# A change to a kernel

A Trainium2 kernel in raw Bass. Each change is traced through the code before it is run; then its result is given, and at the end why.

## The inputs

From the reference program:

~~~python
D_MODEL = 1024
BATCH = 1
SEQ = 512
DEPTH = 2
DEC_BATCH = 8
DEC_SEQ = 16
PAST_LEN = 256
CHUNK = 64
Q_BLOCK = 128
N_A = DEPTH // 2
N_B = DEPTH - N_A
SB_HEADS = 16
SB_HEAD_DIM = D_MODEL // SB_HEADS
SB_WIDTH = SB_HEADS * SB_HEAD_DIM
DA_HEADS = 8
DA_HEAD_DIM = D_MODEL // (2 * DA_HEADS)
DA_V_DIM = 2 * DA_HEAD_DIM
DA_WIDTH = DA_HEADS * DA_V_DIM
DA_QK_WIDTH = DA_HEADS * 2 * DA_HEAD_DIM
ROT_DIM = DA_HEAD_DIM // 4
ROPE_THETA = 500000.0
NORM_EPS = 1e-6
MASK_VALUE = -1e30
kernel_name = "yoco_stickbreak_diffattn_stream_step"
_drawn_inputs = setup_inputs
def setup_inputs(seed: int = 0) -> dict:
    key = jax.random.key(seed)
    ks = jax.random.split(key, 32)
    f32 = jnp.float32
    D = D_MODEL
    sd = D ** -0.5
    def nrm(k, shape, s=1.0):
        return jax.random.normal(k, shape, f32) * s
    def gain(k, shape):
        return 1.0 + 0.05 * jax.random.normal(k, shape, f32)
    return {
        "x_prompt": nrm(ks[0], (BATCH, SEQ, D)),
        "x_sample": nrm(ks[1], (DEC_BATCH, DEC_SEQ, D)),
        "c_prompt": nrm(ks[2], (BATCH, D)),
        "c_sample": nrm(ks[3], (DEC_BATCH, D)),
        "cache_a_k": nrm(ks[4], (N_A, DEC_BATCH, PAST_LEN, SB_HEADS, SB_HEAD_DIM)),
        "cache_a_v": nrm(ks[5], (N_A, DEC_BATCH, PAST_LEN, SB_HEADS, SB_HEAD_DIM)),
        "cache_b_k": nrm(ks[6], (DEC_BATCH, PAST_LEN, DA_HEADS, 2, DA_HEAD_DIM)),
        "cache_b_v": nrm(ks[7], (DEC_BATCH, PAST_LEN, DA_HEADS, DA_V_DIM)),
        "ln_pre_a": gain(ks[8], (N_A, D)),
        "ln_post_a": gain(ks[9], (N_A, D)),
        "mod_w_a": nrm(ks[10], (N_A, D, 3 * D), sd),
        "mod_b_a": nrm(ks[11], (N_A, 3 * D), 0.02),
        "w_in_a": nrm(ks[12], (N_A, D, 4 * SB_WIDTH), sd),
        "w_out_a": nrm(ks[13], (N_A, SB_WIDTH, D), SB_WIDTH ** -0.5),
        "ln_kv": gain(ks[14], (D,)),
        "mod_w_kv": nrm(ks[15], (D, 2 * D), sd),
        "mod_b_kv": nrm(ks[16], (2 * D,), 0.02),
        "w_kv_b": nrm(ks[17], (D, DA_QK_WIDTH + DA_WIDTH), sd),
        "ln_pre_b": gain(ks[18], (N_B, D)),
        "ln_post_b": gain(ks[19], (N_B, D)),
        "mod_w_b": nrm(ks[20], (N_B, D, 3 * D), sd),
        "mod_b_b": nrm(ks[21], (N_B, 3 * D), 0.02),
        "w_in_b": nrm(ks[22], (N_B, D, DA_QK_WIDTH + DA_WIDTH), sd),
        "w_out_b": nrm(ks[23], (N_B, DA_WIDTH, D), DA_WIDTH ** -0.5),
        "lambda_q1": nrm(ks[24], (N_B, DA_HEAD_DIM), 0.1),
        "lambda_k1": nrm(ks[25], (N_B, DA_HEAD_DIM), 0.1),
        "lambda_q2": nrm(ks[26], (N_B, DA_HEAD_DIM), 0.1),
        "lambda_k2": nrm(ks[27], (N_B, DA_HEAD_DIM), 0.1),
        "subln_b": gain(ks[28], (N_B, DA_V_DIM)),
    }
def setup_inputs(seed=0):
    import zlib
    import numpy as np
    out = dict(_drawn_inputs(seed))
    spreads = {}
    factors = {'mod_b_kv': 2.701, 'lambda_q1': 5.746, 'lambda_k1': 8.0}
    for name, (base, spread) in spreads.items():
        noise = np.random.default_rng([zlib.crc32(name.encode()), seed]).standard_normal(out[name].shape)
        drawn = base * np.exp(spread * noise) if base else spread * noise
        out[name] = __import__('jax').numpy.asarray(drawn.astype(out[name].dtype))
    for name, factor in factors.items():
        out[name] = (out[name] * factor).astype(out[name].dtype)
    return out
~~~

## The kernel

This version passes the check below. Parts that the changes do not touch are left out, as marked.

~~~python
import math
from contextlib import ExitStack
import numpy as np
import concourse.bass as bass
from concourse import mybir
from concourse.alu_op_type import AluOpType as ALU
F32 = mybir.dt.float32
BF16 = mybir.dt.bfloat16
F32R = mybir.dt.float32r
ACT = mybir.ActivationFunctionType
AX = mybir.AxisListType
P = 128
# ... lines 13 to 16 left out
NSEQ = 8
NEW = 16
# ... lines 19 to 22 left out
KEYS = PAST + NEW
PAIRS = 8
# ... lines 25 to 33 left out
HEAD = 8
# ... lines 35 to 39 left out
def constant_table():
# ... lines 41 to 46 left out
    for s in range(NSEQ):
        t[p % 32 == 1 + s, C_EXS + NEW * s:C_EXS + NEW * (s + 1)] = 1.0
    inv = np.float32(500000.0) ** (-np.arange(0, ROT, 2, dtype=np.float32) / np.float32(ROT))
    for i in range(TT):
        pos = (P * i + p) if i < NT else PAST + p % NEW
# ... lines 52 to 54 left out
    comp = (p // NEW) % 2
    t[:, C_M0] = comp == 0
    t[:, C_M1] = comp == 1
    for g in range(2):
        t[p, C_PAIR + P * g + NEW * (4 * g + p // 32) + p % NEW] = 1.0
    return t
def mask_table():
    q, k = np.arange(P)[:, None], np.arange(P)[None, :]
    return np.concatenate([
        np.where(k < q, 0.0, NEG), np.where(k // HD <= q // HD, 0.0, NEG),
        np.where(np.arange(NEW)[None, :] < q % NEW, 0.0, NEG), np.eye(P)], axis=1).astype(np.float32)
def build(nc, i, o):
    ctx = ExitStack()
    with ctx:
# ... lines 69 to 78 left out
        X, RA, RB, RC, RD, KN = (region(20) for _ in range(6))
# ... lines 80 to 98 left out
        maskf = cut(RD, 16, n=3 * P + NEW)
        maskb = sb("maskb", [P, 2 * P + NEW + P], BF16)
        mask_sb, mask_da = maskb[:, 0:P], maskb[:, P:2 * P]
        mask_new, identb = maskb[:, 2 * P:2 * P + NEW], maskb[:, 2 * P + NEW:]
# ... lines 103 to 129 left out
        kbT, qbT, vb, kbn, qbn, obuf = feat(RA), feat(RB), tok(RD), tok(KN), tok(X), tok(X)
# ... lines 131 to 146 left out
        vcb = [halves(kbT, 4 * b) for b in range(2)]
        vnewb = [qbT[:, 2 * b:2 * b + 2, 0:SEQ] for b in range(2)]
        ktcb = [cut(KN, 8.5 * b, k=PAIRS, n=KEYS) for b in range(2)]
        qbb = cut(KN, 17, k=PAIRS, n=32)
        WTW = P + NEW
        swT = cut(KN, 18, k=3, n=WTW)
        gate0 = G[0][:, :, :].rearrange("p a n -> p (a n)")
        spr, cmat, osb = cut(gate0, 0, g=2, n=KEYS), cut(gate0, 3, g=2, n=P), cut(gate0, 4, b=4, n=2 * P)
        osq = qbT[:, 4:6, 0:SEQ]
# ... lines 156 to 178 left out
        o_rows, x_scratch = i["o_scratch"].rearrange("s q g j n -> s q (g j n)"), i["x_scratch"]
# ... lines 180 to 200 left out
        order = [0] * NF + [4, 5, 14, 15, 6, 7, 8, 9, 10, 11, 12, 13]
# ... lines 202 to 250 left out
        s_ghi, s_glo, s_g, s_gr = ([sem(f"g_{n}_{l}") for l in "ab"] for n in ("w_high", "w_low", "projected", "read"))
# ... lines 252 to 260 left out
        (d_kt, d_krA, d_krV, d_q, d_s, d_mx, d_nb, d_p, d_rc, d_rs, d_cm, d_wt, d_wtr, d_o, d_or) = (
# ... lines 262 to 264 left out
        d_k, d_v, d_vn, d_out = ([sem(f"d_{n}{b}") for b in range(2)] for n in ("k_in", "v_in", "vnew_in", "o_out"))
# ... lines 266 to 351 left out
        def h_columns(name):
            return slice(0, SEQ if name == "yb" else TOK)
        def split_behind(idx):
            return {1: (0,), 2: (1,), 3: (2,), 4: (3,), 6: (4,), 7: (5,), 8: (6,), 9: (7,)}.get(idx, ())
        tr_out = {"ka": kT, "qa": qT, "kb": kbT, "q1b": qbT}
# ... lines 357 to 370 left out
        def _(sp):
# ... lines 372 to 403 left out
                    .then_inc(s_x[t], 16)
            load_first(1)
            load_first(2)
            load(1)
            load_first(3)
            load(2)
            sp.wait_ge(s_macc, 2)
            load_first(4)
            sp.dma_start(const[:, C_EXP:C_N], i["consts"][:, C_EXP:C_N]).then_inc(s_const, 16)
            sp.dma_start(maskf, i["masks"]).then_inc(s_mask, 16)
            sp.dma_start(lamv, i["lam"].partition_broadcast(P)).then_inc(s_lam_in, 16)
            sp.dma_start(subs[:, :], i["subln_b"].rearrange("a (n b) -> (a n) b", b=1)).then_inc(s_lam_in, 16)
            load_batch(0)
            load(3)
            load_batch(1)
            sp.wait_ge(s_xh0, TT)
            for l, (bias, ln) in enumerate(((i["mod_b_a"], i["ln_post_a"]), (i["mod_b_b"], i["ln_post_b"]))):
                sp.dma_start(gvec[l][0], bias[0, 2 * D:3 * D].partition_broadcast(P)).then_inc(s_gb, 16)
                sp.dma_start(gvec[l][1], ln[0].partition_broadcast(P)).then_inc(s_gb, 16)
            for n in range(2, SL * YA):
                if n + 2 < SL * YA:
                    load(n + 2)
                if n - 1 in event_slots and n - 1 != event_slots[-1]:
                    e = event_slots.index(n - 1) + 1
                    load_batch(2 * e)
                    load_batch(2 * e + 1)
            def gates(l, slots, between):
                def one(p):
                    sp.dma_start(wraw[p % 2].rearrange("p (k n) -> p k n", k=KT), gcols[l][:, :, P * p:P * (p + 1)])\
                        .then_inc(s_gw[l][p % 2], 16)
                sp.wait_ge(s_wlo, slots - 1)
                one(0)
                sp.wait_ge(s_wlo, slots)
                one(1)
                for p in range(2, PAIRS):
                    sp.wait_ge(s_glo[l], HEAD + p - 1)
                    one(p)
                    between(p)
            def load_k(s, b):
                for k in range(PK):
                    sp.dma_start(kc[b][:, k], caches["ak"][s, :, k]).then_inc(c_k[b], 16)
            def next_k(s, b):
                sp.wait_ge(c_kt, s * 4 + (HEAD - 4))
                load_k(s, b)
            def load_v(s, b):
                sp.wait_ge(c_av, s + (HEAD - 1))
                for k in range(PK):
                    sp.dma_start(vc[b][:, k], caches["av"][s, :, k]).then_inc(c_v[b], 16)
                sp.dma_start(vnew[b][0:NEW, :], av_rows[s]).then_inc(c_vn[b], 16)
            def early_a(p):
                if p == 2:
                    sp.wait_ge(s_mu, BATCHES)
                    load_k(0, 0)
                elif p == 6:
                    sp.wait_ge(a_z, HEAD + 8 * 4)
                    load_k(1, 1)
            gates(0, SL * YA, early_a)
            sp.wait_ge(s_glo[0], HEAD + PAIRS)
            load(SL * YA)
            load(SL * YA + 1)
            sp.wait_ge(s_stored["av"], 32)
            sp.wait_ge(a_z, HEAD + 8 * PAIRS)
            load_v(0, 0)
            sp.wait_ge(a_av, HEAD + PAIRS)
            load_v(1, 1)
            next_k(2, 0)
            with sp.Fori(1, NSEQ // 2 - 1) as it:
                for b in range(2):
                    next_k(it * 2 + (b + 1), 1 - b)
                    load_v(it * 2 + b, b)
            next_k(NSEQ - 1, 1)
            load_v(NSEQ - 2, 0)
            load_v(NSEQ - 1, 1)
            sp.wait_ge(c_z, HEAD + 2 * NSEQ)
            sp.dma_start(x[:, 0:NT, :], i["x_prompt"].rearrange("b (t p) n -> p (b t) n", p=P)).then_inc(s_xr, 16)
            sp.dma_start(x[:, NT, :], i["x_sample"].rearrange("s q n -> (s q) n")).then_inc(s_xr, 16)
            for n in range(SL * YA + 2, SL * B0 + 2):
                load(n)
            for t in range(TT):
                sp.wait_ge(s_x2, t + 1)
# ... lines 484 to 496 stand in the diff
            def load_vb(s, b):
                sp.wait_ge(d_o, s + (HEAD - 1))
                for k in range(PK):
                    sp.dma_start(vcb[b][:, k], caches["bv"][s, :, k]).then_inc(d_v[b], 16)
                sp.dma_start(vnewb[b][0:NEW], bv_rows[s].rearrange("q (c n) -> q c n", c=2)).then_inc(d_vn[b], 16)
            def early_b(p):
                if p == 2:
                    sp.dma_start(kcb[1], caches["bk"][1]).then_inc(d_k[1], 16)
                elif p == 6:
                    sp.wait_ge(s_stored["bv"], 32)
                    sp.wait_ge(b_s, HEAD + NT * 4)
                    load_vb(0, 0)
            gates(1, SL * YB, early_b)
            sp.wait_ge(s_glo[1], HEAD + PAIRS)
            sp.dma_start(kcb[0], caches["bk"][0]).then_inc(d_k[0], 16)
            sp.wait_ge(b_s, HEAD + NT * PAIRS)
            load_vb(1, 1)
            load_kb(2, 0)
            for s in range(2, NSEQ - 1):
                load_kb(s + 1, (s + 1) % 2)
                load_vb(s, s % 2)
                if s == NSEQ - 2:
# ... lines 519 to 531 stand in the diff
            sp.wait_ge(s_tr, tr_of["og"][-1][0] + 1)
            sp.dma_start(x[:, :, :], x_scratch).then_inc(s_xr, 16)
            for n in range(SL * YB + 4, SL * len(chunks)):
                load(n)
            for t in range(TT):
                sp.wait_ge(s_x2, TT + t + 1)
                sp.dma_start(out_p["y"][:, t, :] if t < NT else out_s["y"], x[:, t, :]).then_inc(s_out, 16)
            sp.wait_ge(s_out, 16 * TT)
            sp.wait_ge(s_stored["bk"], 32)
        @block.gpsimd
        def _(pool):
            for s in (c_q, d_q):
                pool.sem_inc(s, HEAD)
            zeros = [0]
            def zero(a):
                zeros[0] += 1
                nc.gpsimd.memset(a, 0.0).then_inc(s_zero, 1)
                pool.wait_ge(s_zero, zeros[0])
            def store(name, src, ci):
                wait_chunk_read(pool, ci)
                pool.dma_start(out_p[name], src[:, 0:NT, :]).then_inc(s_stored[name], 16)
                pool.dma_start(out_s[name], src[:, NT, :]).then_inc(s_stored[name], 16)
            def stage_new(s, b, kt_src, q_src, kt_dst, q_dst, done, z_done):
                pool.wait_ge(z_done, s * 2 + HEAD)
                new = bass.ds(s * NEW + SEQ, NEW)
                copies = [(kt_dst[b][:, :, PAST:KEYS], kt_src[:, :, new]), (q_dst[0:HD, :, 0:NEW], q_src[0:HD, :, new]),
                          (q_dst[HD:P, :, NEW:32], q_src[HD:P, :, new])]
                for n, (dst, src) in enumerate(copies):
                    nc.gpsimd.tensor_copy(dst, src).then_inc(done, 1)
                    pool.wait_ge(done, s * 3 + (HEAD + n + 1))
            store("ak", knat, 3)
            store("av", v, 5)
            pool.wait_ge(a_t, HEAD + 8 * PAIRS)
            zero(qb)
            with pool.Fori(0, NSEQ // 2) as it:
                for b in range(2):
                    stage_new(it * 2 + b, b, kT, qT, ktc, qb, c_q, c_z)
            pool.wait_ge(s_rot, 1)
            store("bk", kbn, 9)
            store("bv", vb, 11)
            pool.wait_ge(s_tr, tr_of["kb"][-1][0] + 1)
            pool.wait_ge(s_stored["bk"], 32)
            zero(qbb)
# ... lines 575 to 587 stand in the diff
            act.wait_ge(s_c, 16)
            act.wait_ge(s_cz, 2)
            nc.scalar.activation(cT[:, :, 0:ROWS], cin, ACT.Silu).then_inc(s_silu_c, 1)
            def x_square(stage, dst, t):
                nc.scalar.activation(dst[:, t, :], x[:, t, :], ACT.Square,
                                     accum_out=ss[:, TT * stage + t:TT * stage + t + 1]).then_inc(s_ss, 1)
            def x_root(a, n):
                act.wait_ge(s_ss, n)
                nc.scalar.activation(ss[:, a:a + 1], ss[:, a:a + 1], ACT.Sqrt, bias=epsilon[:, :], scale=1.0 / D)\
                    .then_inc(s_sqrt, 1)
            def x_normed(dst, t):
                act.wait_ge(s_rstd, TT + t + 1)
                nc.scalar.activation(dst[:, t, :], x[:, t, :], ACT.Copy, scale=rstd[:, TT + t:TT + t + 1])\
                    .then_inc(s_xhA, 1)
            def w_high(n):
                if n >= SL * len(chunks):
                    return
                act.wait_ge(s_w[n % 2], 16 * (n // 2 + 1))
                if n >= 2:
                    wait_slot_used(act, n - 2)
                nc.scalar.activation(whl[:, n % 2, 0, :], wraw[n % 2], ACT.Copy).then_inc(s_whi, 1)
            def h_high(name, k):
                split_ready(act, name, k)
                n = h_columns(name)
                nc.scalar.activation(hhi[:, k, n], h_src[name][:, k, n], ACT.Copy).then_inc(s_hhi, 1)
            def y_root(layer, t):
                act.wait_ge(s_yv, layer * TT + t + 1)
                nc.scalar.activation(yvar[:, 2, t:t + 1], yvar[:, 1, t:t + 1], ACT.Sqrt).then_inc(s_ysr, 1)
            def y_square(ci, t):
                act.wait_ge(s_pj, TT * ci + t + 1)
                act.wait_ge(s_pjA, freed[ci, t][0][1] - 1)
                nc.scalar.activation(junk[t % 2], ps[t][:, :], ACT.Square, scale=D ** -0.5,
                                     accum_out=ysq[:, chunks[ci][2], t:t + 1]).then_inc(s_pjA, 1)
            def y_end(layer):
                for t in range(TT):
                    y_square((YA, YB)[layer] + 1, t)
                    if layer == 0 and t:
                        act.wait_ge(s_x2, t)
                        x_square(1, xh2, t - 1)
                    y_root(layer, t)
                    if layer == 0 and t:
                        x_root(TT + t - 1, TT + t)
                        if t - 1 in NORM_ACT:
                            x_normed(xh2, t - 1)
                if layer == 0:
                    act.wait_ge(s_x2, TT)
                    x_square(1, xh2, NT)
                    x_root(TT + NT, 2 * TT)
                    w_high(SL * B0)
            def read(ci):
                kind, c = chunks[ci][0], chunks[ci][2]
                if kind[0] == "y":
                    if c == 1:
                        return y_end(int(ci >= YB))
                    for t in range(TT):
                        y_square(ci, t)
                    return
                for t in range(TT):
                    for e, v_ in freed[ci, t]:
                        if e == "act":
                            act.wait_ge(s_pj, TT * ci + t + 1)
                            nc.scalar.activation(dst_of[kind][:, t, NC * (c % 2):NC * (c % 2 + 1)], ps[t][:, :],
                                                 ACT.Copy).then_inc(s_pjA, 1)
            def read_group(stage, idx, dst):
                n, grp = tr_of[stage][idx]
                if "act" in uses[n][0]:
                    act.wait_ge(s_tr, n + 1)
                    nc.scalar.activation(tr_dst(dst, grp), tr_bank(n, grp), ACT.Copy).then_inc(s_trA, 1)
            def g_high(l, p, b):
                act.wait_ge(s_gw[l][b], (p - b) * 8 + 16)
                act.wait_ge(s_g[l], p * 2 + (HEAD - 2))
                nc.scalar.activation(whl[:, b, 0, :], wraw[b], ACT.Copy).then_inc(s_ghi[l], 1)
            def stream(c0, c1, split=1, ahead=0, gates=None):
                for n in range(SL * c0, SL * c1):
                    if SL * c0 + split <= n + 1 < SL * c1 + ahead:
                        w_high(n + 1)
                    for stage, idx in beside_slot(n):
                        read_group(stage, idx, tr_out[stage])
                    if gates is not None and n == SL * c1 - 1:
                        wait_slot_used(act, n - 1)
# ... lines 668 to 703 left out
            def read_g(l, p, half):
                act.wait_ge(s_g[l], p * 2 + (HEAD + half + 1))
                nc.scalar.activation(gT[l][:, p, 320 * half:320 * (half + 1)], ps[7][:, 0:320], ACT.Copy).then_inc(s_gr[l], 1)
# ... lines 707 to 735 left out
            with act.Fori(0, PAIRS // 2 - 1) as it:
                for b in range(2):
                    pair_a(it * 2 + b, b, True)
# ... lines 739 to 754 left out
            def sample_a(s, b, more, silus=()):
                if more:
                    read_k(ktc, bank_a, c_kt, c_krA, s + 1)
                for g in range(2):
# ... lines 759 to 761 left out
                    nc.scalar.activation(sAT[0:NEW, g, 2, :], ps[4 + g][0:NEW, 2 * P:3 * P], ACT.Copy).then_inc(c_at, 1)
# ... lines 763 to 776 left out
            act.wait_ge(s_gr[0], HEAD + 2 * PAIRS)
# ... lines 778 to 783 left out
                h_high("ya", k - 1)
            h_high("ya", KT - 1)
            stream(YA, B0, split=2)
            modulate(hkv32)
            act.wait_ge(s_xs, 16 * TT)
            act.wait_ge(s_lam, 1)
            nc.scalar.activation(small[:, 2:4], small[:, 0:2], ACT.Exp).then_inc(s_lamx, 1)
            stream(B0, YB, 3, gates=1)
            act.wait_ge(s_stored["bk"], 32)
            def exps(p, u):
                w = P * (NT - u)
                act.wait_ge(b_nb, p * NT + (HEAD + u + 1))
                act.wait_ge(b_t, p * NT + (HEAD + u - 1))
                for c in range(2):
                    nc.scalar.activation(pr[:, u % 2, c, 0:w], ps[2 * (u % 2) + c][:, 0:w], ACT.Exp,
                                         bias=small[:, 16 + 4 * u + c:17 + 4 * u + c], scale=SCALE,
                                         accum_out=small[:, 32 + 4 * u + c:33 + 4 * u + c]).then_inc(b_p, 1)
            def read_wt(p, u):
                w = P * (NT - u)
                act.wait_ge(b_t, p * NT + (HEAD + u + 1))
                act.wait_ge(b_o, p * NT + (HEAD + u - 1))
                nc.scalar.activation(wT[:, u % 2, 0:w], ps[4 + u % 2][:, 0:w], ACT.Copy).then_inc(b_wt, 1)
            def read_o(p, u):
                act.wait_ge(b_o, p * NT + (HEAD + u + 1))
                nc.scalar.activation(obuf[:, NT - 1 - u, bass.ts(p, P)], ps[6][:, 0:P], ACT.Copy,
                                     scale=small[:, 34 + 4 * u:35 + 4 * u]).then_inc(b_or, 1)
            def pair_b(p, b, more):
                for u in range(NT):
                    if u < NT - 1:
                        exps(p, u + 1)
                    elif more:
                        exps(p + 1, 0)
                    read_wt(p, u)
                    if u:
                        read_o(p, u - 1)
                    if u == 1:
                        read_g(1, p, 0)
                        if more:
                            g_high(1, p + 1, 1 - b)
                if more:
                    read_o(p, NT - 1)
                read_g(1, p, 1)
            read_group("q2b", 0, qbT)
            exps(0, 0)
            for idx in range(1, len(HALVES[1])):
                read_group("q2b", idx, qbT)
            with act.Fori(0, PAIRS // 2 - 1) as it:
                for b in range(2):
                    pair_b(it * 2 + b, b, True)
            pair_b(PAIRS - 2, 0, True)
            pair_b(PAIRS - 1, 1, False)
            def exps_s(s):
                for g in range(2):
                    act.wait_ge(d_nb, s * 2 + (HEAD + g + 1))
                    act.wait_ge(d_wt, s + HEAD)
                    nc.scalar.activation(spr[:, g, :], ps[2 + g][:, 0:KEYS], ACT.Exp, bias=small[:, 18 + g:19 + g],
                                         scale=SCALE, accum_out=small[:, 20 + g:21 + g]).then_inc(d_p, 1)
            def squares(t):
                act.wait_ge(s_oss, t + HEAD)
                nc.scalar.activation(osq, obuf[:, t, :].rearrange("p (c n) -> p c n", c=2), ACT.Square).then_inc(s_osq, 1)
            def sample_b(s, b, more, tile=None, silus=()):
                if more:
                    read_k(ktcb, bank_b, d_kt, d_krA, s + 1)
                if s == NT + 1:
                    head_root(slice(0, NT * PAIRS), 1)
                if s == NSEQ - 2:
                    act.wait_ge(s_gr[1], HEAD + 2 * PAIRS)
                    w_high(SL * YB)
                act.wait_ge(d_wt, s + (HEAD + 1))
                act.wait_ge(d_o, s + HEAD)
                nc.scalar.activation(swT[:, 0:2, 0:P], ps[4][:, 0:2 * P].rearrange("p (k n) -> p k n", k=2), ACT.Copy)
                nc.scalar.activation(swT[0:NEW, 2, 0:P], ps[4][0:NEW, 2 * P:3 * P], ACT.Copy).then_inc(d_wtr, 1)
                if s == NT + 1:
                    nc.scalar.activation(small[:, 5:6], const[:, C_ID:C_ID + 1], ACT.Exp)
                if more:
                    exps_s(s + 1)
                if tile is not None:
                    squares(tile)
                for k in silus:
                    silu(1, k)
# ... lines 864 to 870 stand in the diff
                nc.scalar.activation(osum[:, columns], osum[:, columns], ACT.Sqrt).then_inc(s_osr, 1)
            act.wait_ge(b_t, HEAD + NT * PAIRS)
            read_k(ktcb, bank_b, d_kt, d_krA, 0)
            read_o(PAIRS - 1, NT - 1)
            exps_s(0)
            for s in range(NSEQ - 1):
                sample_b(s, s % 2, True, s if s < NT else None, (0,) if s == NSEQ - 2 else ())
            sample_b(NSEQ - 1, 1, False, silus=(1,))
            silu(1, 2)
            w_high(SL * YB + 1)
            silu(1, 3)
            h_high("yb", 1)
            silu(1, 4)
            h_high("yb", 2)
            for k in (5, 6, 7):
                silu(1, k)
            act.wait_ge(s_oin, 16)
            squares(NT)
            h_high("yb", 3)
            h_high("yb", 4)
            head_root(slice(NT * PAIRS, TT * PAIRS), 2)
            for k in (5, 6, 7):
                h_high("yb", k)
            for j in range(2):
                wait_group_read(act, "og", ("s", j))
                part = (slice(None), slice(4 * j, 4 * j + 4), slice(SEQ, TOK))
                nc.scalar.activation(hhi[part], gT[1][part], ACT.Copy).then_inc(s_hhs, 1)
            stream(YB, len(chunks), 2)
        @block.vector
        def _(dve):
            chain = [0]
            def link(ins):
                chain[0] += 1
                ins.then_inc(s_dve, 1)
                dve.wait_ge(s_dve, chain[0])
            for s in (a_ex, a_mul, a_or, c_ex, c_mul, c_od, c_krV, b_mx, b_nb, b_rc, b_c1, b_w, d_mx, d_nb, d_rc, d_rs,
                      d_cm, d_krV, s_oss, *s_glo):
                dve.sem_inc(s, HEAD)
            nc.vector.memset(cT[:, :, ROWS:32], 0.0).then_inc(s_cz, 1)
            nc.vector.memset(epsilon[:, :], EPS).then_inc(s_cz, 1)
            def inverse_root(a, pos=None):
                dve.wait_ge(s_sqrt, (a if pos is None else pos) + 1)
                nc.vector.reciprocal(rstd[:, a:a + 1], ss[:, a:a + 1]).then_inc(s_rstd, 1)
            def normed(stage, dst, t, done, pos=None):
                a = TT * stage + t
                dve.wait_ge(s_rstd, (a if pos is None else pos) + 1)
                nc.vector.tensor_scalar(dst[:, t, :], x[:, t, :], rstd[:, a:a + 1], None, ALU.mult).then_inc(done, 1)
            def read_partial(m):
                if m >= 2:
                    dve.wait_ge(s_mout, task_end[max(pos for pos in range(len(order)) if sum_of(pos) == m - 2)])
                if m < NF:
                    dve.wait_ge(s_macc, m + 1)
                    w = 2 * P * (PIECES[m][1] - PIECES[m][0])
                else:
                    dve.wait_ge(s_mu, SL * (m - NF + 1))
                    w = NC
                nc.vector.tensor_copy(msum(m)[:, 0:w], ps[5][:, 0:w]).then_inc(s_msum, 1)
            def finish_task(n):
                pos, r = tasks[n]
                group, _, c = mods[order[pos]]
                dve.wait_ge(s_mout, n + 1)
                if pos < NF:
                    k, w = slice(*PIECES[pos]), PIECES[pos][1] - PIECES[pos][0]
                    sh, sc = (mod_bank(n)[:, w * ROWS * a:w * ROWS * (a + 1)].rearrange("p (k r) -> p k r", k=w) for a in range(2))
                    b0, b1, ln = (t_[:, a, k].unsqueeze(2).to_broadcast([P, w, ROWS]) for t_, a in ((biasT, 0), (biasT, 1), (lnT, 0)))
                    scale = modT[:, 1, k, :]
                    link(nc.vector.tensor_tensor(scale, sc, b1, ALU.add))
                    link(nc.vector.tensor_scalar(scale, scale, 1.0, None, ALU.add))
                    link(nc.vector.tensor_tensor(scale, scale, ln, ALU.mult))
                    nc.vector.tensor_tensor(modT[:, 0, k, :], sh, b0, ALU.add).then_inc(s_mdone, 1)
                elif c < 4:
                    vi = {"a": 0, "kv": 2, "b": 4}[group] + c // 2
                    k = slice(4 * (c % 2), 4 * (c % 2) + 4)
                    dst = modT[:, vi, k, :]
                    bias = biasT[:, vi, k].unsqueeze(2).to_broadcast([P, 4, ROWS])
                    src = mod_bank(n)[:, 0:4 * ROWS].rearrange("p (k r) -> p k r", k=4)
                    if vi % 2 == 0:
                        nc.vector.tensor_tensor(dst, src, bias, ALU.add).then_inc(s_mdone, 1)
                    else:
                        link(nc.vector.tensor_tensor(dst, src, bias, ALU.add))
# ... lines 951 to 953 left out
                else:
                    layer = 0 if group == "a" else 1
                    half = slice(NC * (c - 4), NC * (c - 3))
# ... lines 957 to 1021 left out
            def g_low(l, p, b):
                dve.wait_ge(s_ghi[l], p + (HEAD + 1))
# ... lines 1024 to 1055 left out
            def sample_affine(dst, n, j, vs):
                k = slice(*PIECES[j]) if vs == 0 else slice(4 * j, 4 * (j + 1))
                w = k.stop - k.start
                d = dst[:, k, SEQ:TOK].rearrange("p k (s q) -> p k s q", s=NSEQ)
                src = ps[uses[n][1]][:, 0:P * w].rearrange("p (k s q) -> p k s q", k=w, q=NEW)
                sc, sh = (modT[:, vs + a, k, 1:ROWS].unsqueeze(3).to_broadcast([P, w, NSEQ, NEW]) for a in (1, 0))
# ... lines 1062 to 1172 left out
            def take_o(s):
                dve.wait_ge(c_ot, s + (HEAD + 1))
                for h in range(2):
                    rows = slice(HD * h, HD * (h + 1))
                    own = bank_a(("o", s, 0))[rows, 0:2 * P].rearrange("p (a n) -> p a n", a=PAIRS)[:, :, NEW * h:NEW * (h + 1)]
                    ins = nc.vector.tensor_copy(qT[rows, :, bass.ds(s * NEW + SEQ, NEW)], own)
# ... lines 1179 to 1273 left out
            read_group("q2b", 1, qbT)
            rotate_tile(NT)
            for idx in range(2, len(HALVES[1])):
                read_group("q2b", idx, qbT)
            maxes(0, 1)
            with dve.Fori(0, PAIRS // 2 - 1) as it:
                for b in range(2):
                    pair_b(it * 2 + b, b, True)
            pair_b(PAIRS - 2, 0, True)
            pair_b(PAIRS - 1, 1, False)
            def soft_s(s):
                for g in range(2):
                    dve.wait_ge(d_s, s * 2 + (HEAD + g + 1))
# ... lines 1287 to 1303 left out
            def head_variance(c0, c1):
                dve.wait_ge(s_oss, HEAD + c1)
                c = slice(PAIRS * c0, PAIRS * c1)
                nc.vector.tensor_scalar(osum[:, c], osum[:, c], 1.0 / P, EPS, ALU.mult, ALU.add).then_inc(s_ov, 1)
            def head_scale(n, c0, c1):
                c = slice(PAIRS * c0, PAIRS * c1)
# ... lines 1310 to 1323 left out
            for s in range(NSEQ):
                read_k(ktcb, bank_b, d_kt, d_krV, s)
# ... lines 1326 to 1356 left out
            for j in range(2):
                dve.wait_ge(s_hhs, j + 1)
                part = (slice(None), slice(4 * j, 4 * j + 4), slice(SEQ, TOK))
# ... lines 1360 to 1364 left out
        def _(pe):
            for s in (a_z, a_t, a_av, c_kt, c_z, c_t, c_av, c_ot, b_s, b_t, b_o, d_kt, d_s, d_wt, d_o, *s_g):
# ... lines 1367 to 1376 left out
            def second(n):
# ... lines 1378 to 1383 left out
                rows = slice(0, P) if pos < NF else slice(r0, r0 + HD)
# ... lines 1385 to 1437 left out
            def project(ci, name):
# ... lines 1439 to 1446 left out
                for k, t in steps:
# ... lines 1448 to 1469 left out
                    tt = slice(P * t, P * (t + 1))
# ... lines 1471 to 1497 left out
            def gate(l, p, b, n):
# ... lines 1499 to 1501 left out
                if kq == 0:
                    pe.wait_ge(s_gr[l], p * 2 + (HEAD + half))
                w = [whl[:, b, a, :].rearrange("p (k n) -> p k n", k=KT) for a in range(2)]
                for k in (2 * kq, 2 * kq + 1):
                    tt = slice(320 * half, 320 * (half + 1))
# ... lines 1507 to 1510 left out
            def scores_a(p, two):
                for u in (2 * two, 2 * two + 1):
                    h, q = UNITS[u]
                    rows, w = slice(HD * h, HD * (h + 1)), P * (q + 1)
# ... lines 1515 to 1598 left out
            def sample_a(s, b, more, first=False):
# ... lines 1600 to 1603 left out
                for g in range(2):
                    pe.wait_ge(c_mul, s * 2 + (HEAD + g + 1))
                    pe.wait_ge(c_at, s * 2 + (HEAD + g - 1))
                    for k in range(3):
                        w = P if k < 2 else NEW
# ... lines 1609 to 1615 left out
                for k in range(3):
                    w = P if k < 2 else NEW
                    for g in range(2):
                        if k == 0:
                            pe.wait_ge(c_at, s * 2 + (HEAD + g + 1))
                        for j in range(4):
                            pair = slice(P * (4 * g + j), P * (4 * g + j + 1))
                            v_ = vc[b][:, k, g, P * j:P * (j + 1)] if k < 2 else vnew[b][0:NEW, pair]
# ... lines 1624 to 1626 left out
            turn_k(kc, turned, bank_a, read_a, c_k, PK, c_kt, 0, gates_read=s_gr[0])
# ... lines 1628 to 1646 left out
            def scores_b(p, u):
# ... lines 1648 to 1650 left out
                for c in range(2):
                    rows = slice(HD * c, HD * (c + 1))
                    mm(ps[2 * (u % 2) + c][:, 0:w], qbT[rows, p, P * q:P * (q + 1)], kbT[rows, p, 0:w], start=True, stop=True)
# ... lines 1654 to 1669 left out
            def pair_b(p, b, more):
# ... lines 1671 to 1680 left out
                if not more:
                    turn_k(kcb, turned_b, bank_b, read_b, d_k, 1, d_kt, 0, gates_read=s_gr[1])
# ... lines 1683 to 1696 left out
            def sample_b(s, b, more):
# ... lines 1698 to 1701 left out
                for k in range(3):
                    w = P if k < 2 else NEW
# ... lines 1704 to 1707 left out
                if more:
                    scores_s(s + 1, ktcb, 1 - b, qbb, (d_krA, d_krV), d_q, d_s, d_p, False)
# ... lines 1710 to 1715 left out
                pe.wait_ge(d_or, s + HEAD)
                for k in range(3):
                    w = P if k < 2 else NEW
                    for g in range(2):
                        for j in range(4):
                            hh = 4 * g + j
                            v_ = vcb[b][:, k, g, P * j:P * (j + 1)] if k < 2 else vnewb[b][0:NEW, g, P * j:P * (j + 1)]
                            last = mm(ps[5][32 * j:32 * j + 32, P * g:P * (g + 1)], swT[0:w, k, NEW * hh:NEW * hh + 32], v_,
# ... lines 1724 to 1726 left out
            scores_s(0, ktcb, 0, qbb, (d_krA, d_krV), d_q, d_s, d_p, False)
            for s in range(NSEQ):
                sample_b(s, s % 2, s + 1 < NSEQ)
            pe.wait_ge(d_or, HEAD + NSEQ)
# ... lines 1731 to 1734 left out
_OUTS = [("y_p", (1, SEQ, D)), ("y_s", (NSEQ, NEW, D)), ("ak_p", (1, 1, SEQ, 16, HD)), ("av_p", (1, 1, SEQ, 16, HD)),
         ("bk_p", (1, SEQ, 8, 2, HD)), ("bv_p", (1, SEQ, 8, P)), ("ak_s", (1, NSEQ, NEW, 16, HD)),
         ("av_s", (1, NSEQ, NEW, 16, HD)), ("bk_s", (NSEQ, NEW, 8, 2, HD)), ("bv_s", (NSEQ, NEW, 8, P))]
def kernel(**inputs):
# ... lines 1739 to 1756 left out
    ins["x_scratch"] = nc.dram_tensor("x_scratch", (P, TT, D), F32, kind="Internal").ap()
    ins["o_scratch"] = nc.dram_tensor("o_scratch", (NSEQ, NEW, 2, 4, P), F32, kind="Internal").ap()
# ... lines 1759 to 1761 left out
~~~

## The check

Each version is built for the chip and then run in the instruction-level simulator with its race detector on. The run must end, and the outputs must be finite and agree with the reference within bounds. A version can fail by a data race, a semaphore race, a deadlock, NaN or inf, wrong values, a read of memory that it has not written, or a refusal by the build. The simulator fills memory that was never written with NaN and refuses most reads of bytes that still belong to an earlier tile.

## Change 1, to the kernel above

~~~diff
--- before.py
+++ after.py
@@ -484,13 +484,6 @@
                 sp.dma_start(x_scratch[:, t, :], x[:, t, :]).then_inc(s_xs, 16)
             for n in range(SL * B0 + 2, SL * YB):
                 load(n)
-            def rows_out(s):
-                q = s // 2 % 2
-                sp.wait_ge(d_or, s + (HEAD + 2))
-                for j in range(4):
-                    heads = slice(2 * P * j, 2 * P * (j + 1))
-                    sp.dma_start(o_rows[s:s + 2, :, heads].rearrange("s q n -> q s n"),
-                                 osb[32 * j:32 * j + NEW, 2 * q:2 * q + 2]).then_inc(d_out[q], 16)
             def load_kb(s, b):
                 sp.wait_ge(d_kt, s * 4 + (HEAD - 4))
                 sp.dma_start(kcb[b], caches["bk"][s]).then_inc(d_k[b], 16)
@@ -519,13 +512,9 @@
                     sp.wait_ge(d_kt, HEAD + 4 * (NSEQ - 1))
                     load(SL * YB)
                     load(SL * YB + 1)
-                if s % 2:
-                    rows_out(s - 3)
             load_vb(NSEQ - 1, 1)
-            rows_out(NSEQ - 4)
-            rows_out(NSEQ - 2)
             for q in range(2):
-                sp.wait_ge(d_out[q], HEAD + 16 * 4 * NSEQ // 4)
+                sp.wait_ge(d_out[q], 16 * 4 * NSEQ // 4)
             sp.dma_start(obuf[:, NT, :], o_rows.rearrange("s q n -> (s q) n")).then_inc(s_oin, 16)
             load(SL * YB + 2)
             load(SL * YB + 3)
@@ -575,13 +564,23 @@
             zero(swT[:, :, P:WTW])
             pool.wait_ge(b_t, HEAD + NT * PAIRS)
             pool.wait_ge(b_o, HEAD + NT * PAIRS - 1)
-            with pool.Fori(0, NSEQ // 2) as it:
-                for b in range(2):
-                    stage_new(it * 2 + b, b, kbT, qbT, ktcb, qbb, d_q, d_s)
+            def rows_out(s):
+                q = s // 2 % 2
+                pool.wait_ge(d_or, s + (HEAD + 2))
+                for j in range(4):
+                    heads = slice(2 * P * j, 2 * P * (j + 1))
+                    pool.dma_start(o_rows[s:s + 2, :, heads].rearrange("s q n -> q s n"),
+                                 osb[32 * j:32 * j + NEW, 2 * q:2 * q + 2]).then_inc(d_out[q], 16)
+            for n in range(NSEQ):
+                stage_new(n, n % 2, kbT, qbT, ktcb, qbb, d_q, d_s)
+                if n % 2 and n > 1:
+                    rows_out(n - 3)
+            rows_out(NSEQ - 4)
+            rows_out(NSEQ - 2)
         @block.scalar
         def _(act):
             for s in (a_sig, a_at, c_sig, c_krA, c_at, c_or, b_p, b_wt, b_or, d_p, d_krA, d_wtr, d_or, s_osq,
-                      *d_out, *s_ghi, *s_gr):
+                      *s_ghi, *s_gr):
                 act.sem_inc(s, HEAD)
             act.dma_start(lnT[:, :, :], i["lnT"]).then_inc(s_vec, 16)
             act.dma_start(biasT[:, :, :], i["biasT"]).then_inc(s_vec, 16)
@@ -864,7 +863,8 @@
                 if not more:
                     h_high("yb", 0)
                 act.wait_ge(d_o, s + (HEAD + 1))
-                act.wait_ge(d_out[s // 2 % 2], s // 4 * 64 + HEAD)
+                if s >= 4:
+                    act.wait_ge(d_out[s // 2 % 2], s // 4 * 64)
                 nc.scalar.activation(osb[:, s % 4], ps[5][:, 0:2 * P], ACT.Copy).then_inc(d_or, 1)
             def head_root(columns, n):
                 act.wait_ge(s_ov, n)
~~~

### Trace

1. The hunks in order.
   - SP, first hunk: `rows_out` is removed (waits `d_or`, reads `osb`, writes `o_rows`, increments `d_out[q]`).
   - SP, second hunk: the calls `rows_out(s - 3)`, `rows_out(NSEQ - 4)` and `rows_out(NSEQ - 2)` go. The final waits on `d_out[q]` lose their `HEAD`.
   - Pool: the Fori over `stage_new` becomes a Python loop over n, with `rows_out` defined on Pool, called at odd n > 1, and called twice after the loop.
   - ACT, start: `*d_out` leaves the list of semaphores raised by `HEAD`.
   - ACT, `sample_b`: the `d_out` wait is made only for s >= 4, with threshold `s // 4 * 64`.

2. Start value of `d_out`. ACT no longer raises it by 8, so it starts at 0. The Trainium skill (DMA: Bandwidth & Descriptors) asks that a DMA semaphore be 0 at first DMA use. The printed uses of `d_out` are the increments in `rows_out`, the SP wait and the ACT wait, and both waits drop `HEAD`. For s < 4 the old wait was for 8, equal to the start value, so omitting it loses nothing once the start value is 0. This is consistent.

3. Operands of the moved DMA. `osb[32 * j:32 * j + NEW, 2 * q:2 * q + 2]` is 16 partitions x 2 slots x 256 columns. The destination, 2 rows s by 16 q by 256 columns rearranged to `q s n`, is also 16 x 2 x 256. The partition step is in dim 0 only. Both sides are SBUF or DRAM, and a Pool DMA may even cast, so the issuing engine is legal. Within one call the four j values write heads 0:256, 256:512, 512:768 and 768:1024, which are disjoint. Legality closes.

4. Does `stage_new` change when unrolled? n = 0 gives b = 0 and columns 512:528. n = 3 gives b = 1 and columns 560:576. n = 7 gives b = 1 and columns 624:640. Its waits `s * 2 + HEAD` are 8, 14 and 22, as with `it * 2 + b`. The `done` counts run s * 3 + 9 to s * 3 + 11, so they end at 32 for n = 7. These match the Fori version.

5. Can Pool now deadlock, since it waits on `d_or` between stagings? At n = 3, `stage_new(3)` waits for `d_s` >= 14, then `rows_out(0)` waits for `d_or` >= 10, which is ACT after s = 1. `stage_new(3)` is already issued, so the scores for 3 are not held. At n = 5, `rows_out(2)` waits for `d_or` >= 12, which is ACT s = 3. ACT s = 4 needs `d_out[0]` >= 64, supplied by `rows_out(0)`, four DMAs of 16 issued at n = 3.

6. The late trips. ACT s = 6 needs `d_out[1]` >= 64, supplied by `rows_out(2)` at n = 5. `stage_new(7)` needs `d_s` >= 22, the scores of sample 6, issued within PE's sample 5. The following Pool wait is `d_or` >= 14, ACT s = 5, which needs only `d_out[0]` >= 64. No wait depends on a later Pool instruction, so no cycle appears in the printed lines.

7. Reuse of `osb`. Slot `s % 4` at s = 4 is slot 0, read by `rows_out(0)`; ACT waits for all 64 of `d_out[0]`. At s = 5 the same count covers slot 1. At s = 6 and s = 7, `d_out[1]` >= 64 covers slots 2 and 3. Can `rows_out(4)` feed the waits at s = 4 or 5 early? It needs `d_or` >= 14, which comes after ACT has written s = 5, so it cannot. Reuse closes.

8. The call list, by hand. The old SP loop `for s in range(2, NSEQ - 1)` ran s = 2 to 6. Its odd values 3 and 5 gave `rows_out(0)` and `rows_out(2)`, and the tail added `rows_out(4)` and `rows_out(6)`. The new loop is `for n in range(NSEQ)` with `if n % 2 and n > 1`, so n = 3, 5 and 7 give `rows_out(0)`, `rows_out(2)` and `rows_out(4)`. The tail then has `rows_out(NSEQ - 4)`, which is `rows_out(4)` again, and `rows_out(6)`. `rows_out(4)` is issued twice.

9. Is anything between the two issues of `rows_out(4)`? The second begins with `pool.wait_ge(d_or, 14)`, already met by the first. No wait on `d_out[0]` stands between them on Pool. The second set therefore writes `o_rows[4:6]`, all four head ranges, while the first set may still be writing the same DRAM bytes. The Trainium skill (DMA: Bandwidth & Descriptors, two DMAs through the same engine are not ordered) says that even one queue does not order a DMA's write against a later DMA's, and that the completion semaphore is the ordering available. The two writes carry the same values from slots 0 and 1, so the numbers would stay right, but the accesses overlap unordered.

10. The counts on SP. `d_out[0]` now receives 64 + 64 + 64 = 192, while SP waits for 16 * 4 * 8 // 4 = 128. `d_out[1]` receives 128 and SP waits for 128. With two sets of `rows_out(4)` in flight, increments of the second can fill in for the first on the wait for 128. That is a semaphore ambiguity too.

11. The consumer. After the waits, SP issues `sp.dma_start(obuf[:, NT, :], o_rows...)`, reading all of `o_scratch`. `d_out[1]` = 128 proves that `rows_out(6)` landed. That set was issued after the duplicate.

12. Weighing. Start values, operand shapes, staging, slot reuse and deadlock all close. The duplicated `rows_out(4)` is certain in the trace. It yields a write/write overlap on `o_scratch` as soon as the second set is issued, then the under-counted SP wait (a semaphore race). The write/write pair comes first in program order and holds on every schedule, so a data race is the forecast, with a semaphore race as the nearest alternative. A pass would need the detector to treat Pool's DMAs as completing in queue order.

Verdict before the run: it fails with a data race (chance of passing: 9 in 100).

### Result

The version failed with a data race.

~~~text
RaceCondition: Single-core race (core 0)
WRITE(o_scratch) without proper synchronization with prior op WRITE(o_scratch) that updates d_o_out0 to 80, but this WRITE only waited on d_o_out0 >= 64. Both are SDMA packets (numbered per (queue, engine) ring, over the whole run, in the order their producers registered them): prior is packets on SWDGE queue 0 (qPoolDynamic) engines 0,1,2,3,4,5,6,7,8,9,10,11,12,13,14,15 (#16 on engine 0); current is packets on SWDGE queue 0 (qPoolDynamic) engines 0,1,2,3,4,5,6,7,8,9,10,11,12,13,14,15 (#20 on engine 0): same ring (engine 0), but no packet from #16 up to (not including) #20 carries DMB or WB, a [cut]
Prior Instruction I-657 :  PL DMACopy wait:S[d_o_read]>=14 out=[dt.float32@o_scratch_set+65536:[[1024, 16], [16384, 2], [1, 256]]] in=[dt.float32@gate_a_set+1024:[[2048, 16], [256, 2], [1, 256]]] queue=qPoolDynamic mode=Copy oob_is_err=True cce_op=AluOpType.bypass single_packet=False ant_dge_precooked=False  update:S[d_o_out0]+=16
Current Instruction I-662 :  PL DMACopy wait:S[d_o_read]>=14 out=[dt.float32@o_scratch_set+65536:[[1024, 16], [16384, 2], [1, 256]]] in=[dt.float32@gate_a_set+1024:[[2048, 16], [256, 2], [1, 256]]] queue=qPoolDynamic mode=Copy oob_is_err=True cce_op=AluOpType.bypass single_packet=False ant_dge_precooked=False  update:S[d_o_out0]+=16
~~~

## Trying a fix

Steps 8 and 9 found it: I-657 and I-662 are both `rows_out(4)`, writing `o_scratch` rows 4 and 5 after `d_o_read` >= 14, the second knowing only `d_o_out0` >= 64. The repair must issue this set once; the tail `rows_out(NSEQ - 4)` is the surplus call.

~~~diff
--- before.py
+++ after.py
@@ -576,5 +576,4 @@
                 if n % 2 and n > 1:
                     rows_out(n - 3)
-            rows_out(NSEQ - 4)
             rows_out(NSEQ - 2)
         @block.scalar
~~~

The calls become `rows_out(0)`, `rows_out(2)`, `rows_out(4)` and `rows_out(6)`, with disjoint rows of `o_rows`. Each `d_out` semaphore ends at 128, as SP waits. The second set of each waits on `d_or` from ACT, after ACT's waits for 64, so it cannot fill them early. No new wait appears. The remaining risk is a fault in the left-out lines that the first race hid; a pass is likely. Chance of passing: 90 in 100.

The patched version passed the check.

The run confirms that issuing `rows_out(4)` once suffices in the simulator; the patched version was not run on a chip. The patch cures the fault: it adds no wait, keeps the DMAs on Pool and gives up no part of the change. The tail's other call, `rows_out(NSEQ - 2)`, is single, so no second printed place needs mending. No run tested the dropped `HEAD` counts or the unrolled staging alone.

## Why change 1 failed

The rule that decides the case is in the Trainium skill (DMA: Bandwidth & Descriptors): on one queue a DMA's write is not ordered after an earlier DMA's write, and the ordering that a kernel author has is the wait on the earlier DMA's completion semaphore. Before the change the SP loop ended at s = 6, so `rows_out(NSEQ - 4)` in the tail was the only call for rows 4 and 5.

On a chip the duplicate writes carry equal bytes. `d_out[0]` can reach 192, so SP's wait for 128 can pass before all of rows 4 and 5 has landed. This is not run.

The trace in hindsight. The forecast was right. Step 8 decided it, by counting the calls of the new loop against the old one; step 9 named the write/write pair that the check reported. The counts of step 10, 192 on `d_out[0]` against a wait for 128, recompute correctly. The result settles the doubt at the end of step 12: the detector does not take the writes of two Pool DMAs on one ring as ordered by the queue. The message names the write/write pair alone, so the run does not test the ambiguous SP wait of step 10; in the patched version each `d_out[q]` receives exactly 128, so it is gone. Step 2 rested on the printed uses of `d_out`, with other lines left out.

To carry over. When a block of DMA calls moves to another engine's loop with different bounds, list the arguments of every call, loop and tail together, and compare the total increments with the final wait; a transfer issued twice with nothing between (a wait on its completion semaphore, say) that orders the second after the first races with itself even on one queue.
